# A change to a kernel

A Trainium2 kernel in raw Bass. Each change is traced through the code before it is run; then its result is given, and at the end why.

## The inputs

From the reference program:

~~~python
D_MODEL = 2048
BATCH = 1
SEQ = 256
DEPTH = 2
DIFF_HEADS = 8
DIFF_QK_DIM = 64
DIFF_V_DIM = 128
DIFF_WIDTH = DIFF_HEADS * DIFF_V_DIM
MLA_HEADS = 8
MLA_Q_RANK = 512
MLA_KV_RANK = 512
MLA_NOPE_DIM = 128
MLA_ROPE_DIM = 64
MLA_V_DIM = 128
MLA_WIDTH = MLA_HEADS * MLA_V_DIM
MIX_WIDTH = DIFF_WIDTH + MLA_WIDTH
IN_SIZES = (
    DIFF_HEADS * 2 * DIFF_QK_DIM,
    DIFF_HEADS * 2 * DIFF_QK_DIM,
    DIFF_WIDTH,
    DIFF_WIDTH,
    MLA_Q_RANK,
    MLA_KV_RANK,
    MLA_ROPE_DIM,
    MLA_WIDTH,
)
IN_WIDTH = sum(IN_SIZES)
ROPE_THETA = 10000.0
NUM_BUCKETS = 32
MAX_DISTANCE = 128
BLOCK_Q = 128
EPS = 1e-6
NEG_INF = -1e30
DEPTH_2 = 1
N_MEM = 256
D_MIX = D_MODEL
D_CONV = 3 * D_MIX // 8
D_POOL = 3 * D_MIX // 8
D_XATT = D_MIX // 4
CONV_HEAD_DIM = 128
CONV_HEADS = D_CONV // CONV_HEAD_DIM
CONV_WIDTH = 3
POOL_WINDOWS = (2, 4, 8, 16)
POOL_GROUPS = len(POOL_WINDOWS)
POOL_GROUP_DIM = D_POOL // POOL_GROUPS
XATT_HEADS = 4
XATT_HEAD_DIM = D_XATT // XATT_HEADS
def setup_inputs(seed=0):
    out = dict(first_inputs(seed))
    for name, value in second_inputs(seed + 1).items():
        if name != "x":
            out[name + "_2"] = value
    return out
def setup_inputs(seed=0):
    import zlib
    import numpy as np
    out = dict(_drawn_inputs(seed))
    spreads = {}
    factors = {'diff_subln_g': 5.209,
     'mla_q_norm_g': 8.0,
     'mla_kv_norm_g': 8.0,
     'g_mem_2': 8.0,
     'ffn_conv_b_2': 22.634,
     'pool_scale_2': 7.294,
     'g_ffn_2': 4.304}
    for name, (base, spread) in spreads.items():
        noise = np.random.default_rng([zlib.crc32(name.encode()), seed]).standard_normal(out[name].shape)
        drawn = base * np.exp(spread * noise) if base else spread * noise
        out[name] = __import__('jax').numpy.asarray(drawn.astype(out[name].dtype))
    for name, factor in factors.items():
        out[name] = (out[name] * factor).astype(out[name].dtype)
    return out
~~~

## The kernel

This version passes the check below. Parts that the changes do not touch are left out, as marked.

~~~python
import math
from contextlib import ExitStack
import numpy as np
import concourse.bass as bass
from concourse import mybir
from concourse.alu_op_type import AluOpType as ALU
F32 = mybir.dt.float32
F32R = mybir.dt.float32r
BF16 = mybir.dt.bfloat16
I32 = mybir.dt.int32
ACT = mybir.ActivationFunctionType
AX_X = mybir.AxisListType.X
P = 128
SEQ = 256
T = SEQ // P
D = 2048
KT = D // P
LAYERS = 2
# ... lines 19 to 21 left out
HEADS = 8
DQ = 64
DV = 128
NOPE, ROPE = 128, 64
RANK = 512
WIDTH = HEADS * DV
# ... lines 28 to 48 left out
FT = D_FF // P
# ... lines 50 to 60 left out
C_MEM, C_LAYER = 2, 28
# ... lines 62 to 73 left out
TURNS_PRO = -2
WARM = 11
TB_PRO = TURNS_PRO
# ... lines 77 to 97 stand in the diff
X_SCORE = [41, 44, 47, 50]
# ... lines 99 to 152 left out
    first = {0: [3], 1: [4], 2: [5], 3: [6], 4: [7], 5: [8], 6: [9], 7: [10], 8: [11, 12], 9: [13, 14]}
# ... lines 154 to 166 left out
    ident = np.eye(P, dtype=np.float32)
# ... lines 168 to 189 left out
def build(nc, dram, out):
# ... lines 191 to 199 left out
    with ctx:
        def sb(name, shape, dt=F32, stack=ctx):
            return stack.enter_context(nc.sbuf_tensor("sb_" + name, shape, dt))
        def sem(name):
            return ctx.enter_context(nc.semaphore(name))
        ident = sb("ident", [P, P])
# ... lines 206 to 216 left out
        par = sb("par", [P, G_ALL + 2 * T])
# ... lines 218 to 224 stand in the diff
        newton_v = sb("newton_v", [P, 16])
        newton_t = sb("newton_t", [P, 16])
        junk = sb("junk", [P, 512], BF16)
        sumsq_o = sb("sumsq_o", [P, HEADS * T])
# ... lines 229 to 232 left out
        acc = ctx.enter_context(nc.psum_tensor("acc", [P, 4, 512], F32))
        aux = ctx.enter_context(nc.psum_tensor("aux", [P, 4, 512], F32))
        tb = aux[:, 0, :]
        sc1, sc0 = aux[:, 1, :], aux[:, 2, :]
        pv = aux[:, 3, :]
# ... lines 238 to 242 left out
        tb_filled, tb_free = sem("tb_filled"), sem("tb_free")
# ... lines 244 to 260 left out
        x_squared, c_squared, o_squared = sem("x_squared"), sem("c_squared"), sem("o_squared")
        c_rstd, ckv_scaled = sem("c_rstd"), sem("ckv_scaled")
        x_normed = sem("x_normed")
        roped, pool_step = sem("roped"), sem("pool_step")
        scores_ready, row_max, exps_done = sem("scores_ready"), sem("row_max"), sem("exps_done")
        probs_ready, rsum_ready = sem("probs_ready"), sem("rsum_ready")
        pv_filled, pv_free = sem("pv_filled"), sem("pv_free")
        z_silu, gated = sem("z_silu"), sem("gated")
# ... lines 269 to 311 left out
        def round_unit(act, quads, j, unstaged=0, size=UNIT):
# ... lines 313 to 315 left out
            act.activation(w_hi[:, j % RING, 0:size], stage[:, j % RING, 0:size], ACT.Copy).then_inc(hi_ready, 1)
# ... lines 317 to 333 left out
        def product_rows(pe, base, j, lhs, k0, nk, n, pair, first, last, before_tile1=None):
# ... lines 335 to 394 left out
        def evacuated(eng, pairs, c):
            eng.wait_ge(acc_free[c % 2], pairs + (c // 2 + 1))
# ... lines 397 to 409 left out
        def turn(pe, use, src, bank=0, ahead=0, blocks=4):
            if not (isinstance(use, int) and use <= ahead):
                pe.wait_ge(tb_free, use - ahead)
            for i in range(blocks):
                mm = pe.transpose(aux[:, bank, i * P:(i + 1) * P], src(i), ident[:, :])
            mm.then_inc(tb_filled, 1)
        def x_block(c, t):
            return lambda i: x[:, t, (4 * c + i) * P:(4 * c + i + 1) * P]
        def turn_scale(dve, use, split, gains, slot=0, bank=0, blocks=blocks4):
# ... lines 419 to 421 left out
            dve.tensor_tensor(blocks(turn_f32[:, slot, :]), blocks(aux[:, bank, :]), wide(gains, 512 // gains.shape[1]),
                              ALU.mult)\
               .then_inc(tb_free, 1)
        def turn_round(act, use, dst, slot=0, blocks=blocks4):
            act.wait_ge(tb_free, use + 1)
            act.activation(dst, blocks(turn_f32[:, slot, :]), ACT.Copy).then_inc(turn_hi, 1)
# ... lines 428 to 431 left out
        def turn_round_plain(act, use, dst, gain):
            act.wait_ge(tb_filled, use + 1)
            act.activation(dst, blocks4(tb), ACT.Copy, scale=gain).then_inc(turn_hi, 1)
        def turn_rest_plain(dve, turned, dst_hi, dst_lo, gain):
            dve.wait_ge(turn_hi, turned + 1)
            dve.scalar_tensor_tensor(out=dst_lo, in0=blocks4(tb), scalar=gain, in1=dst_hi.bitcast(F32),
                                     op0=ALU.mult, op1=ALU.subtract).then_inc(tb_free, 1)
        def rsqrt(step, dve, y, s, n, mean_of, done=None):
# ... lines 440 to 460 left out
        def x_rstd(step, dve, squares, done=None):
# ... lines 462 to 464 left out
        def square_x(step, act, c, tiles=range(T)):
            for t in tiles:
                step(act.activation(junk[:, :], x[:, t, c * 512:(c + 1) * 512], ACT.Square,
                                    accum_out=sumsq_x[:, t, c:c + 1]))
# ... lines 469 to 473 left out
        b1 = lambda name, shape, dt=F32: sb(name, shape, dt, block1)
        qa = b1("qa", [P, T, WIDTH])
        kz = b1("kz", [P, T, 2 * WIDTH])
# ... lines 477 to 479 left out
        causal = b1("causal", [P, 2 * P])
        query_scale = b1("query_scale", [P, T])
        rope = b1("rope", [P, T, ROPE])
# ... lines 483 to 495 stand in the diff
        qkv_hi = mT[:, 0:4, :, :].rearrange("p k h t -> p (k h t)").rearrange("p (s n) -> p s n", n=UNIT)
# ... lines 497 to 501 left out
        diff_query = lambda h: flat_qa[:, h * SEQ:(h + 1) * SEQ]
        diff_output_of = lambda h, t: flat_qa[:, h * SEQ + t * DV:h * SEQ + (t + 1) * DV]
# ... lines 504 to 506 left out
        value_of = lambda h, t: kvb[:, 1, t * WIDTH + h * DV:t * WIDTH + (h + 1) * DV]
# ... lines 508 to 510 left out
        kr = kz[:, :, 512:512 + ROPE]
        kr_tmp = kz[:, :, 576:576 + ROPE // 2]
        kr2 = kz[:, :, 640:640 + 2 * ROPE]
        q_tmp = kz[:, :, 512:640].rearrange("p a (h e) -> p a h e", e=ROPE // 2)
        key_sum = qb[:, 0, 2 * RANK:2 * RANK + SEQ]
        key_fold = qb[:, 1, 2 * RANK:2 * RANK + ROPE]
# ... lines 517 to 678 left out
        with nc.Block() as block:
            @block.sync
            def _(sp):
# ... lines 682 to 794 left out
                for t, ready, count, cols in ((0, final_last, 2, slice(2 * 512, D)), (0, final_row, 2, slice(0, 2 * 512)),
# ... lines 796 to 798 left out
                    sp.dma_start(by_token(out)[:, t, cols], x[:, t, cols]).then_inc(stored, 16)
                sp.wait_ge(stored, 96)
            @block.gpsimd
            def _(pool):
# ... lines 803 to 814 left out
                pool.dma_start(ident[:, :], dram["c_ident"]).then_inc(consts_loaded, 16)
# ... lines 816 to 824 left out
                for layer in range(LAYERS):
                    pairs = layer * (C_LAYER // 2) + C_MEM // 2
# ... lines 827 to 834 stand in the diff
                        step(pool.tensor_tensor(dst, again(kr[:, t, :], 2), by_head(cos, 2, 2), ALU.mult))
                        step(pool.tensor_tensor(tmp, kr[:, t, h2:ROPE], sin, ALU.mult))
# ... lines 837 to 840 left out
                    for t in range(T):
# ... lines 842 to 851 left out
                        last = pool.tensor_tensor(dst[:, :, :, h2:ROPE], dst[:, :, :, h2:ROPE], q_tmp, ALU.add)
                        if t == 0:
                            step(last)
# ... lines 855 to 861 stand in the diff
                pool.dma_start(mkv[:, :, :], kv_dram).then_inc(mix_loaded, 16)
# ... lines 863 to 873 left out
            def _(pe):
# ... lines 875 to 922 left out
                for layer in range(LAYERS):
                    base = layer * U_LAYER + U_MEM
                    pairs = layer * (C_LAYER // 2) + C_MEM // 2
                    tb0 = layer * TB_LAYER + TB_PRO
                    gain0 = layer * GAIN_LAYER + TURNS_PRO
                    pv0 = layer * PV_LAYER
                    head0 = layer * HEAD_LAYER
# ... lines 930 to 937 stand in the diff
                        pe.matmul(pv[:, first:first + P], tile_(0), val(0), start=True, stop=False)
                        pe.matmul(pv[:, first:first + P], tile_(1), val(1), start=False, stop=True)
# ... lines 940 to 968 stand in the diff
                                               key_of(2 * p + i)[:, 0:keys], start=first, stop=not first)
# ... lines 970 to 976 left out
                        rotated(0, 1, SEQ, False)
# ... lines 978 to 999 stand in the diff
                        return lambda i: output_of(4 * (g - 2) + i, t)
# ... lines 1001 to 1058 left out
                    for u, (kind, i, c) in enumerate(QKV):
# ... lines 1060 to 1073 left out
                        if kind == "seven0":
                            if u == QKV_FIRST_SEVEN[0]:
                                pe.wait_ge(mixed_ready, QKV_MIXED * (layer + 1))
                                if layer > 0:
                                    pe.wait_ge(tb_free, tb0 + 2)
                                    pe.wait_ge(row_max, head0)
                                    pe.wait_ge(pv_free, pv0)
# ... lines 1081 to 1086 left out
                    for u in range(32):
# ... lines 1088 to 1105 left out
                            product_latent_cols(pe, base, U_QKV + u, 0 if u < 24 else 4, c % 2)
# ... lines 1107 to 1134 stand in the diff
                            turn(pe, tb0 + use, lambda i: qb[:, t, j * RANK + i * P:j * RANK + (i + 1) * P])
                    for u in range(32):
                        c, i = u // 8, u % 8
                        if i == 0:
# ... lines 1139 to 1152 stand in the diff
                        c, i = u // 8, u % 8
# ... lines 1154 to 1162 stand in the diff
                            evacuated(pe, pairs, C_OUT + c - 1)
                            turn(pe, tb0 + (X_TB + 2 * (c - 1) + i - 2), x_block(c - 1, i - 2))
# ... lines 1165 to 1172 left out
                def pool_matmul(g):
                    pe.wait_ge(pooled_ready, 3 if g else 2)
                    if g == 0:
                        pe.wait_ge(pool_zeroed, 4)
                        pe.wait_ge(tb_free, TB2 + 4)
# ... lines 1178 to 1181 left out
                    bank = pv if g == 1 else tb
                    for group, pieces in enumerate(POOL_PIECES):
                        first_channel = 0
                        for tile_, p0, n in pieces:
                            if tile_ // 2 == g:
                                col = (tile_ % 2) * SEQ
# ... lines 1188 to 1194 left out
                def cross_heads(u):
                    for h in range(XHEADS):
                        sc = sc1 if h % 2 == 0 else sc0
                        if u == X_SCORE[h]:
                            pe.wait_ge(queries_ready, 1 + h // 2)
                            if h == 0:
                                pe.wait_ge(tb_free, TB2 + 4)
# ... lines 1202 to 1347 left out
            def _(act):
                act.dma_start(par[:, 0:G_ALL], dram["par"]).then_inc(par_loaded, 16)
                def round_raw(g, dst, first_gain, loaded, done):
                    act.wait_ge(loaded[g], 16)
                    for k in range(2 * g, 2 * g + 2):
                        act.activation(dst[:, k, 0, :], raw_T[:, k, :], ACT.Copy,
                                       scale=par[:, first_gain + k:first_gain + k + 1]).then_inc(done, 1)
# ... lines 1355 to 1357 left out
                act.activation(w_hi[:, 0, 0:512], stage[:, 0, 0:512], ACT.Copy).then_inc(first_hi, 1)
# ... lines 1359 to 1361 left out
                act.activation(w_hi[:, 0, 512:UNIT], stage[:, 0, 512:UNIT], ACT.Copy).then_inc(hi_ready, 1)
# ... lines 1363 to 1381 left out
                for layer in range(LAYERS):
                    quads = layer * (U_LAYER // RING) + U_MEM // RING
                    pairs = layer * (C_LAYER // 2) + C_MEM // 2
                    tb0 = layer * TB_LAYER + TB_PRO
                    pv0 = layer * PV_LAYER
                    head0 = layer * HEAD_LAYER
# ... lines 1388 to 1395 left out
                    def copy_bank(use, dst, src=tb):
                        act.wait_ge(tb_filled, tb0 + (use + 1))
                        act.activation(dst, src, ACT.Copy).then_inc(tb_free, 1)
                    def exps(h, parts):
                        act.wait_ge(row_max, head0 + (h + 1))
                        for col, n, r in parts:
                            ins = act.activation(s[:, col:col + n], s[:, col:col + n], ACT.Exp,
                                                 bias=neg_max[:, r:r + 1], accum_out=row_sum[:, r:r + 1])
# ... lines 1404 to 1431 stand in the diff
                                                 scale=inv_sum[:, r:r + 1])
# ... lines 1433 to 1443 stand in the diff
                            evacuated(act, pairs, C_Z + c)
                            z = kz[:, :, c * 512:(c + 1) * 512]
# ... lines 1446 to 1455 left out
                    for u in range(U_QKV):
                        if u - 4 in QKV_LAST_SEVEN:
                            third = QKV_LAST_SEVEN.index(u - 4) + 1
                            multiplied(act, quads * 4, u - 1)
                            act.activation(qkv_part(2 * third, 0), m_first, ACT.Copy).then_inc(m_copied, 1)
# ... lines 1461 to 1488 left out
                    def copy_cols(u, chunk, dst):
                        multiplied(act, quads * 4, U_QKV + u)
                        pair = chunk % 2
                        act.activation(dst, acc[:, 2 * pair:2 * pair + 2, 0:SEQ], ACT.Copy).then_inc(acc_free[pair], 1)
# ... lines 1493 to 1498 left out
                    for u in range(32):
# ... lines 1500 to 1508 left out
                        if u == 18:
                            act.wait_ge(c_rstd, layer + 1)
                            for t in range(T):
                                ckv = qb[:, t, RANK:2 * RANK]
                                ins = act.activation(ckv, ckv, ACT.Copy, scale=rstd_c[:, T + t:T + t + 1])
# ... lines 1514 to 1528 stand in the diff
                            for t in range(T):
                                c_step(act.activation(junk[:, :], qb[:, t, j * RANK:(j + 1) * RANK], ACT.Square,
                                                      accum_out=sumsq_c[:, T * j + t:T * j + t + 1]))
# ... lines 1532 to 1534 left out
                    for u in range(32):
                        if u == 0:
# ... lines 1537 to 1546 stand in the diff
                        rounded(U_QKV + 64 + u)
# ... lines 1548 to 1555 left out
                        if layer == 0 and c > 0 and 4 <= i < 7 and 3 * (c - 1) + i - 4 < 8:
                            part, t = divmod(3 * (c - 1) + i - 4, 2)
                            act.wait_ge(mem_rows[part], 16)
                            m_step(act.activation(junk[:, :], mem[:, t, part * 512:(part + 1) * 512], ACT.Square,
                                                  accum_out=sumsq_m[:, t, part:part + 1]))
# ... lines 1561 to 1565 left out
                def cross_heads(u):
                    for h in range(XHEADS):
# ... lines 1568 to 1579 left out
                        if u == X_OUT[h] + 1:
                            act.wait_ge(xo_filled, h + 1)
                            act.activation(mT[:, 12 + h, 0, :], pv[:, 0:SEQ], ACT.Copy).then_inc(xo_hi, 1)
                def pool_round(u):
                    if u - 1 in POOL_OUT:
                        g = POOL_OUT.index(u - 1)
                        act.wait_ge(pool_scaled, g + 1)
                        act.activation(mT[:, 6 + 2 * g:8 + 2 * g, 0, :], pool_f[:, :, :], ACT.Copy).then_inc(pool_hi, 1)
# ... lines 1588 to 1697 left out
            def _(dve):
# ... lines 1699 to 1733 left out
                for j in range(U_MEM):
# ... lines 1735 to 1745 left out
                    if j == 6:
                        dve.wait_ge(bias_filled, 1)
                        dve.tensor_tensor(bias_e, sc1[0:HEADS, 0:SEQ + P], future, ALU.add).then_inc(bias_read, 1)
                        for l in range(LAYERS):
                            for i in range(2):
                                ins = dve.tensor_tensor_reduce(out=dot_tmp, in0=lam_raw[:, l, 2 * i, :],
                                                               in1=lam_raw[:, l, 2 * i + 1, :], scale=1.0, scalar=0.0,
                                                               op0=ALU.mult, op1=ALU.add,
                                                               accum_out=dots[:, 2 * l + i:2 * l + i + 1])
# ... lines 1755 to 1766 left out
                for layer in range(LAYERS):
                    base = layer * U_LAYER + U_MEM
                    pairs = layer * (C_LAYER // 2) + C_MEM // 2
                    tb0 = layer * TB_LAYER + TB_PRO
                    gain0 = layer * GAIN_LAYER + TURNS_PRO
                    turn0 = layer * TURN_LAYER + TURNS_PRO
                    head0 = layer * HEAD_LAYER
# ... lines 1774 to 1777 left out
                            rest_unit(dve, base, j + LEAD)
# ... lines 1779 to 1809 stand in the diff
                                                 op0=ALU.mult, op1=ALU.add)
                        step(dve.scalar_tensor_tensor(out=two(s[:, 2 * SEQ:3 * SEQ]), in0=aux[:, 1:3, SEQ:SEQ + P],
                                                      scalar=query_scale[:, 0:1], in1=again(causal[:, P:2 * P], 2),
# ... lines 1813 to 1822 stand in the diff
                        if g < 2:
                            o = flat_qa.rearrange("p (h t d) -> p h t d", h=HEADS, t=T)[:, 4 * g:4 * g + 4, t, :]
# ... lines 1825 to 1831 stand in the diff
                        if u in MLA_SCORE:
                            mla_max(MLA_SCORE[u])
# ... lines 1834 to 1894 left out
                    for u in range(32):
# ... lines 1896 to 1900 left out
                        if u == 17:
# ... lines 1902 to 1911 stand in the diff
                            rest(U_QKV + u)
# ... lines 1913 to 1915 left out
                        if u in C_TURN:
                            j, t, use = C_TURN[u]
                            if j == 0:
                                turn_scale(dve, tb0 + use, gain0 + (2 + 2 * j + t), gain_c[:, 4 * j:4 * j + 4])
                            turn_rest(dve, turn0 + (2 + 2 * j + t), token_part(mT, j, t, 0), token_part(mT, j, t, 1))
# ... lines 1921 to 1928 stand in the diff
                            dve.wait_ge(o_squared, layer * (2 * HEADS) + 2 * HEADS)
                            rsqrt(step, dve, rstd_o[:, :], sumsq_o[:, :], HEADS * T, DV)
# ... lines 1931 to 2313 left out
~~~

## The check

Each version is built for the chip and then run in the instruction-level simulator with its race detector on. The run must end, and the outputs must be finite and agree with the reference within bounds. A version can fail by a data race, a semaphore race, a deadlock, NaN or inf, wrong values, a read of memory that it has not written, or a refusal by the build. The simulator fills memory that was never written with NaN and refuses most reads of bytes that still belong to an earlier tile.

## Change 1, to the kernel above

~~~diff
--- before.py
+++ after.py
@@ -77,21 +77,25 @@
 BY_PARTS = 4
 MEM_UNITS = [(0, 0), (1, 0)] + [(c, k) for c in range(2) for k in range(1, 8)]
 MEM_END = [MEM_UNITS.index((c, 7)) for c in range(2)]
-TB_LAYER = 30
+TB_LAYER = 26
 GAIN_LAYER = 12
 TURN_LAYER = 20
-DIFF_TB = [2, 3, 4, 7, 8, 10, 12, 13]
-C_TURN = {10: (0, 0, 5), 11: (0, 1, 6), 19: (1, 0, 9), 21: (1, 1, 11)}
-QR_TB = 14
-KEY_HEAD = 4
-GATE_TURN = {12: (0, 0, 16), 13: (0, 1, 17), 20: (1, 0, 18), 21: (1, 1, 19), 28: (2, 0, 20), 29: (2, 1, 21),
-             36: (3, 0, 22), 37: (3, 1, 23)}
-X_TB = 24
-MLA_PAIRS = HEADS // 2
+PAIRS_OF_HEADS = HEADS // 2
+DIFF_TB = [2, 3, 6, 9]
+DIFF_PV = [0, 2, 5, 7]
+DIFF_MAX = {1: 0, 9: 1, 25: 3}
+DIFF_MIX = {5: 0, 13: 1, 21: 2, 29: 3}
+C_TURN = {13: (0, 0, 4), 14: (0, 1, 5), 20: (1, 0, 7), 21: (1, 1, 8)}
+QR_TB = 10
+KEY_AT, KEY_PV = 20, 4
+GATE_TURN = {12: (0, 0, 12), 13: (0, 1, 13), 20: (1, 0, 14), 21: (1, 1, 15), 28: (2, 0, 16), 29: (2, 1, 17),
+             36: (3, 0, 18), 37: (3, 1, 19)}
+X_TB = 20
+MLA_PV = 9
 MLA_SCORE = {3: 0, 11: 1, 19: 2, 27: 3}
 MLA_TURN = {10: 0, 18: 1, 26: 2, 30: 3}
 MLA_OUT = {11: 0, 19: 1, 27: 2, 31: 3}
-HEAD_LAYER, PV_LAYER = HEADS + MLA_PAIRS, 2 * HEADS + 2 * MLA_PAIRS
+HEAD_LAYER, PV_LAYER = 2 * PAIRS_OF_HEADS, MLA_PV + 2 * PAIRS_OF_HEADS
 QUERY_COLS, KEY_COLS = {18 + n: n for n in range(4)}, {24 + n: n for n in range(4)}
 C_QUERY, C_ROPE, C_KEY, C_VALUE, C_Z, C_OUT = 9, 13, 14, 18, 20, 24
 FIRST_FFN_STEPS, FFN_STEPS, SEVEN_STEPS = 13, 7, 12
@@ -218,7 +222,7 @@
         rstd_m, sumsq_m2 = par[:, G_ALL:G_ALL + T], par[:, G_ALL + T:G_ALL + 2 * T]
         diff_scale = sumsq_m2
         turn_f32 = sb("turn_f32", [P, 2, 512])
-        kT = turn_f32[:, 1, 0:SEQ]
+        kT = turn_f32[:, 1, :].rearrange("p (h k) -> p h k", h=2)
         sumsq_x = sb("sumsq_x", [P, T, 4])
         sumsq2 = sb("sumsq2", [P, T])
         rstd = sb("rstd", [P, T])
@@ -483,13 +487,13 @@
         subln_l = b1("subln_l", [P, 1])
         qrT = b1("qrT", [P, HEADS // 2, SEQ])
         krT = b1("krT", [P, SEQ])
-        s = b1("s", [P, 3 * SEQ])
+        s = b1("s", [P, 6 * SEQ])
         pT = b1("pT", [P, 2, 3 * P])
         lam_l = b1("lam_l", [P, 1])
-        neg_max = b1("neg_max", [P, 4])
-        row_sum = b1("row_sum", [P, 4])
-        inv_sum = b1("inv_sum", [P, 4])
-        mix_f = b1("mix_f", [P, 2])
+        neg_max = b1("neg_max", [P, 8])
+        row_sum = b1("row_sum", [P, 8])
+        inv_sum = b1("inv_sum", [P, 8])
+        mix_f = b1("mix_f", [P, 4])
         sumsq_c = b1("sumsq_c", [P, 4])
         rstd_c = b1("rstd_c", [P, 4])
         dots = b1("dots", [P, 2 * LAYERS])
@@ -827,8 +831,8 @@
                     step = Steps(pool, pool_step, layer * 19)
                     h2 = ROPE // 2
                     by_head = lambda ap, a, b: ap.unsqueeze(1).unsqueeze(1).broadcast_to([P, a, b, ap.shape[1]])
-                    pool.wait_ge(pv_free, layer * PV_LAYER + (2 * KEY_HEAD + 2))
-                    pool.wait_ge(tb_filled, layer * TB_LAYER + (TB_PRO + DIFF_TB[5] + 1))
+                    pool.wait_ge(pv_free, layer * PV_LAYER + (KEY_PV + 1))
+                    pool.wait_ge(tb_filled, layer * TB_LAYER + (TB_PRO + DIFF_TB[2] + 1))
                     for t in range(T):
                         cos, sin = rope[:, t, 0:h2], rope[:, t, h2:ROPE]
                         dst, tmp = kr2[:, t, :].rearrange("p (a e) -> p a e", a=2), kr_tmp[:, t, :]
@@ -855,7 +859,7 @@
                         else:
                             last.then_inc(roped, 1)
                     assert step.n == 19
-                pool.wait_ge(row_max, (LAYERS - 1) * HEAD_LAYER + HEADS)
+                pool.wait_ge(row_max, (LAYERS - 1) * HEAD_LAYER + PAIRS_OF_HEADS)
                 pool.dma_start(gain_mid, dram["final_norm_g"].partition_broadcast(P)).then_inc(gmid_loaded, 16)
                 evacuated(pool, PAIRS2, -2)
                 evacuated(pool, PAIRS2, -1)
@@ -930,8 +934,9 @@
                     def turn_weights(n, cols):
                         if n > 0:
                             pe.wait_ge(pv_free, pv0 + n)
-                        for i, col in enumerate(cols):
-                            mm = pe.transpose(pv[:, i * P:(i + 1) * P], s[:, col:col + P], ident[:, :])
+                        for i, bank in ((0, sc0), (1, pv)):
+                            for j, col in enumerate(cols(i)):
+                                mm = pe.transpose(bank[:, j * P:(j + 1) * P], s[:, col:col + P], ident[:, :])
                         mm.then_inc(pv_filled, 1)
                     def weighted(head, first, val):
                         tile_ = lambda i: pT[:, head, i * P:(i + 1) * P]
@@ -940,29 +945,37 @@
                         return pe.matmul(pv[:, first + P:first + 2 * P], tile_(2), val(0), start=True, stop=True)
                     def outputs(n, val):
                         pe.wait_ge(pv_free, pv0 + n)
-                        weighted(0, 0, val).then_inc(pv_filled, 1)
-                    def diff_scores(h):
-                        pe.wait_ge(tb_free, tb0 + (DIFF_TB[h] + 1))
-                        if h > 0:
-                            pe.wait_ge(row_max, head0 + h)
-                        for col, q, keys in ((0, 1, SEQ), (SEQ, 0, P)):
-                            for m, bank in ((0, sc1), (1, sc0)):
-                                e = slice(m * DQ, (m + 1) * DQ)
-                                mm = pe.matmul(bank[:, col:col + keys], diff_query(h)[e, q * P:(q + 1) * P],
-                                               kT[e, 0:keys], start=True, stop=True)
-                        mm.then_inc(scores_ready, 1)
-                    def diff_turn_weights(h):
-                        pe.wait_ge(probs_ready, layer * HEADS + (h + 1))
-                        turn_weights(2 * h, (0, P, 2 * SEQ))
-                    def diff_outputs(h):
-                        outputs(2 * h + 1, lambda k: kz[:, k, WIDTH + h * DV:WIDTH + (h + 1) * DV])
+                        for i in range(2):
+                            mm = weighted(i, i * SEQ, lambda k: val(i, k))
+                        mm.then_inc(pv_filled, 1)
+                    def diff_scores(p):
+                        pe.wait_ge(tb_free, tb0 + (DIFF_TB[p] + 1))
+                        if p > 0:
+                            pe.wait_ge(row_max, head0 + p)
+                        def scores(bank, col, h, m, q, keys):
+                            e = slice(m * DQ, (m + 1) * DQ)
+                            return pe.matmul(bank[:, col:col + keys], diff_query(2 * p + h)[e, q * P:(q + 1) * P],
+                                             kT[e, h, 0:keys], start=True, stop=True)
+                        scores(sc1, 0, 0, 0, 1, SEQ)
+                        scores(tb, SEQ, 1, 1, 1, SEQ)
+                        for h in range(2):
+                            scores(sc1, SEQ + h * P, h, 0, 0, P)
+                            scores(sc0, SEQ + h * P, h, 1, 0, P)
+                        scores(tb, 0, 1, 0, 1, SEQ)
+                        scores(sc0, 0, 0, 1, 1, SEQ).then_inc(scores_ready, 1)
+                    def diff_turn_weights(p):
+                        pe.wait_ge(probs_ready, layer * PAIRS_OF_HEADS + (p + 1))
+                        turn_weights(DIFF_PV[p], lambda i: (2 * i * SEQ, 2 * i * SEQ + P, (4 + i) * SEQ))
+                    def diff_outputs(p):
+                        outputs(DIFF_PV[p] + 1,
+                                lambda i, k: kz[:, k, WIDTH + (2 * p + i) * DV:WIDTH + (2 * p + i + 1) * DV])
                     def mla_scores(p):
                         if p == 0:
                             evacuated(pe, pairs, C_KEY + 2)
                             evacuated(pe, pairs, C_KEY + 3)
                             pe.wait_ge(tb_free, tb0 + QR_TB + 2)
-                            pe.wait_ge(pv_free, pv0 + 2 * HEADS)
-                        pe.wait_ge(row_max, head0 + (HEADS + p))
+                            pe.wait_ge(pv_free, pv0 + MLA_PV)
+                        pe.wait_ge(row_max, head0 + (PAIRS_OF_HEADS + p))
                         def without_position(col, q, keys, first):
                             for i, bank in ((0, sc1), (1, sc0)):
                                 mm = pe.matmul(bank[:, col:col + keys], query_of(2 * p + i)[:, q * P:(q + 1) * P],
@@ -978,22 +991,15 @@
                         rotated(SEQ, 0, P, True)
                         without_position(SEQ, 0, P, False).then_inc(scores_ready, 1)
                     def mla_turn_weights(p):
-                        pe.wait_ge(rsum_ready, layer * MLA_PAIRS + (p + 1))
-                        pe.wait_ge(pv_free, pv0 + (2 * HEADS + 2 * p))
-                        for i, bank in ((0, sc0), (1, pv)):
-                            for n, col in enumerate((i * SEQ, i * SEQ + P, 2 * SEQ + i * P)):
-                                mm = pe.transpose(bank[:, n * P:(n + 1) * P], s[:, col:col + P], ident[:, :])
-                        mm.then_inc(pv_filled, 1)
+                        pe.wait_ge(rsum_ready, layer * PAIRS_OF_HEADS + (p + 1))
+                        turn_weights(MLA_PV + 2 * p, lambda i: (i * SEQ, i * SEQ + P, 2 * SEQ + i * P))
                     def mla_outputs(p):
                         if p == 0:
                             evacuated(pe, pairs, C_VALUE)
                             evacuated(pe, pairs, C_VALUE + 1)
-                        pe.wait_ge(pv_free, pv0 + (2 * HEADS + 2 * p + 1))
-                        for i in range(2):
-                            mm = weighted(i, i * SEQ, lambda k: value_of(2 * p + i, k))
-                        mm.then_inc(pv_filled, 1)
-                    def diff_block(h):
-                        return lambda i: kz[:, i, h * DV:(h + 1) * DV]
+                        outputs(MLA_PV + 2 * p + 1, lambda i, k: value_of(2 * p + i, k))
+                    def diff_block(p):
+                        return lambda i: kz[:, i % 2, (2 * p + i // 2) * DV:(2 * p + i // 2 + 1) * DV]
                     def gated_block(g, t):
                         if g < 2:
                             return lambda i: diff_output_of(4 * g + i, t)
@@ -1107,28 +1113,30 @@
                         else:
                             product_rows(pe, base, U_QKV + u, mT, (0 if u < 24 else 4) + 2 * i, 2, 512, c % 2,
                                          i == 0, i == 1)
-                        h, r = u // 4, u % 4
+                        p, r = u // 8, u % 8
                         if u == 0:
                             pe.wait_ge(m_free, 2 * (layer + 1))
                             pe.wait_ge(qkv_scaled, 4 * layer + 2)
                         if u == 5:
                             pe.wait_ge(qkv_scaled, 4 * layer + 4)
                         if r == 0:
-                            if h > 0:
-                                diff_turn_weights(h - 1)
-                            turn(pe, tb0 + DIFF_TB[h], diff_block(h), blocks=2)
+                            if p > 0:
+                                diff_turn_weights(p - 1)
+                            turn(pe, tb0 + DIFF_TB[p], diff_block(p))
                         if r == 1:
-                            if h == KEY_HEAD + 1:
-                                pe.wait_ge(pv_free, pv0 + (2 * KEY_HEAD + 1))
-                                evacuated(pe, pairs, 8)
-                                for t in range(T):
-                                    pe.matmul(pv[:, 3 * P + t * ROPE:3 * P + (t + 1) * ROPE],
-                                              key_sum[:, t * P:(t + 1) * P], key_fold, start=True, stop=True)
-                            if h > 0:
-                                diff_outputs(h - 1)
-                            diff_scores(h)
+                            if p > 0:
+                                diff_outputs(p - 1)
+                            diff_scores(p)
+                        if u == KEY_AT:
+                            pe.wait_ge(pv_free, pv0 + KEY_PV)
+                            evacuated(pe, pairs, 8)
+                            for t in range(T):
+                                mm = pe.matmul(pv[:, t * ROPE:(t + 1) * ROPE], key_sum[:, t * P:(t + 1) * P], key_fold,
+                                               start=True, stop=True)
+                            mm.then_inc(pv_filled, 1)
                         if u in C_TURN:
                             j, t, use = C_TURN[u]
+                            pe.wait_ge(row_max, head0 + (p + 1))
                             evacuated(pe, pairs, 6 + j)
                             if j == 1:
                                 pe.wait_ge(ckv_scaled, layer + 1)
@@ -1139,14 +1147,13 @@
                             banks_free(pe, pairs, C_Z + c)
                         product_rows(pe, base, U_QKV + 32 + u, xT, 2 * i, 2, 512, c % 2, i == 0, i == 7)
                         if u == 0:
-                            diff_turn_weights(HEADS - 1)
+                            diff_turn_weights(PAIRS_OF_HEADS - 1)
                             pe.wait_ge(roped, layer + 1)
                             turn(pe, tb0 + QR_TB, lambda i: qr[:, i % 2, (i // 2) * P:(i // 2 + 1) * P])
                         if u == 1:
-                            pe.wait_ge(pv_free, pv0 + (2 * HEADS - 1))
                             for t in range(T):
-                                pe.transpose(pv[:, (2 + t) * P:(3 + t) * P], kr2[:, t, :], ident[:, :])
-                            diff_outputs(HEADS - 1)
+                                pe.transpose(sc1[:, t * P:(t + 1) * P], kr2[:, t, :], ident[:, :])
+                            diff_outputs(PAIRS_OF_HEADS - 1)
                             turn(pe, tb0 + (QR_TB + 1), lambda i: qr[:, i % 2, (2 + i // 2) * P:(3 + i // 2) * P])
                         z_heads(u)
                     for u in range(32):
@@ -1154,9 +1161,9 @@
                         if i == 0:
                             banks_free(pe, pairs, C_OUT + c)
                         if u in (0, 6):
-                            pe.wait_ge(tb_free, tb0 + (22 if u == 0 else 23))
+                            pe.wait_ge(tb_free, tb0 + (18 if u == 0 else 19))
                         product_rows(pe, base, U_QKV + 64 + u, mT, 2 * i, 2, 512, c % 2, i == 0, i == 7,
-                                     (lambda: pe.wait_ge(tb_free, tb0 + 24)) if u == 6 else None)
+                                     (lambda: pe.wait_ge(tb_free, tb0 + 20)) if u == 6 else None)
                         if u < 8:
                             z_heads(32 + u)
                         if c > 0 and i in (2, 3):
@@ -1404,28 +1411,28 @@
                         ins.then_inc(exps_done, 1)
                     def copy_weights(n):
                         act.wait_ge(pv_filled, pv0 + (n + 1))
-                        if n < 2 * HEADS:
-                            act.activation(pT[:, 0, :], pv[:, 0:3 * P], ACT.Copy).then_inc(pv_free, 1)
-                        else:
-                            act.activation(pT[:, :, :], aux[:, 2:4, 0:3 * P], ACT.Copy).then_inc(pv_free, 1)
-                    def diff_output(h):
-                        act.wait_ge(pv_filled, pv0 + (2 * h + 2))
-                        for t, col, r in ((1, 0, 0), (0, P, 2)):
+                        act.activation(pT[:, :, :], aux[:, 2:4, 0:3 * P], ACT.Copy).then_inc(pv_free, 1)
+                    def diff_output(p):
+                        act.wait_ge(pv_filled, pv0 + (DIFF_PV[p] + 2))
+                        tiles = [(i, t, i * SEQ + (1 - t) * P, 2 * i + 4 * (1 - t)) for i in range(2) for t in (1, 0)]
+                        for i, t, col, r in tiles:
+                            n = T * (2 * p + i) + t
                             o_step(act.activation(junk[:, 0:P], pv[:, col:col + P], ACT.Square,
-                                                  scale=inv_sum[:, r:r + 1],
-                                                  accum_out=sumsq_o[:, T * h + t:T * h + t + 1]))
-                        for t, col, r in ((1, 0, 0), (0, P, 2)):
-                            ins = act.activation(diff_output_of(h, t), pv[:, col:col + P], ACT.Copy,
+                                                  scale=inv_sum[:, r:r + 1], accum_out=sumsq_o[:, n:n + 1]))
+                        for i, t, col, r in tiles:
+                            ins = act.activation(diff_output_of(2 * p + i, t), pv[:, col:col + P], ACT.Copy,
                                                  scale=inv_sum[:, r:r + 1])
-                        if h == KEY_HEAD:
-                            for t in range(T):
-                                ins = act.activation(kr[:, t, :], pv[:, 3 * P + t * ROPE:3 * P + (t + 1) * ROPE], ACT.Copy,
-                                                     scale=rstd[:, t:t + 1])
-                        if h == HEADS - 1:
-                            ins = act.activation(krT[:, :], pv[:, 2 * P:4 * P], ACT.Copy)
+                        if p == PAIRS_OF_HEADS - 1:
+                            ins = act.activation(krT[:, :], sc1[:, 0:SEQ], ACT.Copy)
+                        ins.then_inc(pv_free, 1)
+                    def key_rows():
+                        act.wait_ge(pv_filled, pv0 + (KEY_PV + 1))
+                        for t in range(T):
+                            ins = act.activation(kr[:, t, :], pv[:, t * ROPE:(t + 1) * ROPE], ACT.Copy,
+                                                 scale=rstd[:, t:t + 1])
                         ins.then_inc(pv_free, 1)
                     def mla_output(p):
-                        act.wait_ge(pv_filled, pv0 + (2 * HEADS + 2 * p + 2))
+                        act.wait_ge(pv_filled, pv0 + (MLA_PV + 2 * p + 2))
                         for i, t, r in ((0, 1, 0), (0, 0, 2), (1, 1, 1), (1, 0, 3)):
                             col = i * SEQ + (1 - t) * P
                             ins = act.activation(output_of(2 * p + i, t), pv[:, col:col + P], ACT.Copy,
@@ -1433,11 +1440,11 @@
                         ins.then_inc(pv_free, 1)
                     def z_heads(u):
                         if u in MLA_TURN:
-                            copy_weights(2 * HEADS + 2 * MLA_TURN[u])
+                            copy_weights(MLA_PV + 2 * MLA_TURN[u])
                         if u in MLA_OUT:
                             mla_output(MLA_OUT[u])
                         if u - 1 in MLA_SCORE:
-                            exps(HEADS + MLA_SCORE[u - 1],
+                            exps(PAIRS_OF_HEADS + MLA_SCORE[u - 1],
                                  ((0, SEQ, 0), (SEQ, SEQ, 1), (2 * SEQ, P, 2), (2 * SEQ + P, P, 3)))
                         if u > 0 and u % 8 == 0:
                             c = u // 8 - 1
@@ -1514,15 +1521,17 @@
                             ins.then_inc(ckv_scaled, 1)
                         if u == 1:
                             scale_qkv(5)
-                        h, r = u // 4, u % 4
+                        p, r = u // 8, u % 8
                         if r == 0:
-                            if h > 0:
-                                copy_weights(2 * (h - 1))
-                            copy_bank(DIFF_TB[h], kT, tb[:, 0:SEQ])
-                        if r == 1 and h > 0:
-                            diff_output(h - 1)
+                            if p > 0:
+                                copy_weights(DIFF_PV[p - 1])
+                            copy_bank(DIFF_TB[p], turn_f32[:, 1, :])
+                        if r == 1 and p > 0:
+                            diff_output(p - 1)
                         if r == 2:
-                            exps(h, ((0, SEQ, 0), (SEQ, SEQ, 1), (2 * SEQ, P, 2), (2 * SEQ + P, P, 3)))
+                            exps(p, [(n * SEQ, SEQ, n) for n in range(4)] + [(4 * SEQ + n * P, P, 4 + n) for n in range(4)])
+                        if u == KEY_AT:
+                            key_rows()
                         if u in (8, 16):
                             j = u // 8 - 1
                             evacuated(act, pairs, 6 + j)
@@ -1537,10 +1546,10 @@
                             copy_rows(31, C_VALUE + 1, value_rows(1))
                         rounded(U_QKV + 32 + u)
                         if u == 0:
-                            copy_weights(2 * (HEADS - 1))
+                            copy_weights(DIFF_PV[-1])
                             copy_bank(QR_TB, qrT[:, 0:2, :].rearrange("p a k -> p (a k)"))
                         if u == 1:
-                            diff_output(HEADS - 1)
+                            diff_output(PAIRS_OF_HEADS - 1)
                             copy_bank(QR_TB + 1, qrT[:, 2:4, :].rearrange("p a k -> p (a k)"))
                         z_heads(u)
                     for u in range(32):
@@ -1779,31 +1788,33 @@
                     def from_last_key(h, keys):
                         last = bias[:, h, keys - 1:keys]
                         return bass.AP(tensor=last.tensor, offset=last.offset, ap=[last.ap[0], [0, 2], [-1, keys]])
-                    def diff_max(h):
-                        dve.wait_ge(scores_ready, head0 + (h + 1))
+                    def diff_max(p):
+                        dve.wait_ge(scores_ready, head0 + (p + 1))
                         two = lambda ap: ap.rearrange("p (m k) -> p m k", m=2)
-                        dve.scalar_tensor_tensor(out=two(s[:, 0:2 * SEQ]), in0=aux[:, 1:3, 0:SEQ],
-                                                 scalar=diff_scale[:, 1:2],
-                                                 in1=from_last_key(h, SEQ), op0=ALU.mult, op1=ALU.add)
-                        step(dve.scalar_tensor_tensor(out=two(s[:, 2 * SEQ:3 * SEQ]), in0=aux[:, 1:3, SEQ:SEQ + P],
-                                                      scalar=diff_scale[:, 0:1], in1=from_last_key(h, P),
-                                                      op0=ALU.mult, op1=ALU.add))
-                        dve.tensor_reduce(neg_max[:, 0:2], two(s[:, 0:2 * SEQ]), AX_X, ALU.max)
-                        step(dve.tensor_reduce(neg_max[:, 2:4], two(s[:, 2 * SEQ:3 * SEQ]), AX_X, ALU.max))
+                        for h, scores, q, first, keys in ((0, aux[:, 1:3, 0:SEQ], 1, 0, SEQ), (1, two(tb), 1, 2 * SEQ, SEQ),
+                                                          (0, aux[:, 1:3, SEQ:SEQ + P], 0, 4 * SEQ, P),
+                                                          (1, aux[:, 1:3, SEQ + P:2 * SEQ], 0, 5 * SEQ, P)):
+                            ins = dve.scalar_tensor_tensor(out=two(s[:, first:first + 2 * keys]), in0=scores,
+                                                           scalar=diff_scale[:, q:q + 1],
+                                                           in1=from_last_key(2 * p + h, keys), op0=ALU.mult, op1=ALU.add)
+                        step(ins)
+                        four = lambda ap: ap.rearrange("p (m k) -> p m k", m=4)
+                        dve.tensor_reduce(neg_max[:, 0:4], four(s[:, 0:4 * SEQ]), AX_X, ALU.max)
+                        step(dve.tensor_reduce(neg_max[:, 4:8], four(s[:, 4 * SEQ:6 * SEQ]), AX_X, ALU.max))
                         dve.tensor_scalar(neg_max[:, :], neg_max[:, :], -1.0, None, ALU.mult).then_inc(row_max, 1)
-                    def diff_weights(h):
-                        dve.wait_ge(exps_done, head0 + (h + 1))
+                    def diff_weights(p):
+                        dve.wait_ge(exps_done, head0 + (p + 1))
                         step(dve.reciprocal(inv_sum[:, :], row_sum[:, :]))
                         pairs_of = lambda ap, i: ap[:, :].rearrange("p (t m) -> p t m", m=2)[:, :, i]
                         step(dve.scalar_tensor_tensor(out=mix_f[:, :], in0=pairs_of(row_sum, 0), scalar=lam_l[:, 0:1],
                                                       in1=pairs_of(inv_sum, 1), op0=ALU.mult, op1=ALU.mult))
-                        dve.scalar_tensor_tensor(out=s[:, 0:SEQ], in0=s[:, SEQ:2 * SEQ], scalar=mix_f[:, 0:1],
-                                                 in1=s[:, 0:SEQ], op0=ALU.mult, op1=ALU.add)
-                        dve.scalar_tensor_tensor(out=s[:, 2 * SEQ:2 * SEQ + P], in0=s[:, 2 * SEQ + P:3 * SEQ],
-                                                 scalar=mix_f[:, 1:2], in1=s[:, 2 * SEQ:2 * SEQ + P],
-                                                 op0=ALU.mult, op1=ALU.add).then_inc(probs_ready, 1)
+                        for n, (first, keys) in enumerate(((0, SEQ), (2 * SEQ, SEQ), (4 * SEQ, P), (5 * SEQ, P))):
+                            ins = dve.scalar_tensor_tensor(out=s[:, first:first + keys], in0=s[:, first + keys:first + 2 * keys],
+                                                           scalar=mix_f[:, n:n + 1], in1=s[:, first:first + keys],
+                                                           op0=ALU.mult, op1=ALU.add)
+                        ins.then_inc(probs_ready, 1)
                     def mla_max(p):
-                        dve.wait_ge(scores_ready, head0 + (HEADS + p + 1))
+                        dve.wait_ge(scores_ready, head0 + (PAIRS_OF_HEADS + p + 1))
                         two = lambda ap: ap.rearrange("p (m k) -> p m k", m=2)
                         dve.scalar_tensor_tensor(out=two(s[:, 0:2 * SEQ]), in0=aux[:, 1:3, 0:SEQ],
                                                  scalar=query_scale[:, 1:2], in1=again(causal[:, :], 2),
@@ -1813,10 +1824,10 @@
                                                       op0=ALU.mult, op1=ALU.add))
                         dve.tensor_reduce(neg_max[:, 0:2], two(s[:, 0:2 * SEQ]), AX_X, ALU.max)
                         step(dve.tensor_reduce(neg_max[:, 2:4], two(s[:, 2 * SEQ:3 * SEQ]), AX_X, ALU.max))
-                        dve.tensor_scalar(neg_max[:, :], neg_max[:, :], -1.0, None, ALU.mult).then_inc(row_max, 1)
+                        dve.tensor_scalar(neg_max[:, 0:4], neg_max[:, 0:4], -1.0, None, ALU.mult).then_inc(row_max, 1)
                     def mla_sums(p):
-                        dve.wait_ge(exps_done, head0 + (HEADS + p + 1))
-                        dve.reciprocal(inv_sum[:, :], row_sum[:, :]).then_inc(rsum_ready, 1)
+                        dve.wait_ge(exps_done, head0 + (PAIRS_OF_HEADS + p + 1))
+                        dve.reciprocal(inv_sum[:, 0:4], row_sum[:, 0:4]).then_inc(rsum_ready, 1)
                     def gate_outputs(g, t):
                         dve.wait_ge(z_silu, layer * 4 + (g + 1))
                         z = kz[:, t, g * 512:(g + 1) * 512].rearrange("p (h d) -> p h d", h=4)
@@ -1825,7 +1836,7 @@
                             r = rstd_o[:, :].rearrange("p (h t) -> p h t", t=T)[:, 4 * g:4 * g + 4, t]
                             step(dve.tensor_tensor(o, o, wide(r, DV), ALU.mult))
                         else:
-                            dve.wait_ge(pv_free, layer * PV_LAYER + (2 * HEADS + 4 * (g - 1)))
+                            dve.wait_ge(pv_free, layer * PV_LAYER + (MLA_PV + 4 * (g - 1)))
                             o = kvb[:, 0, :].rearrange("p (h t d) -> p h t d", h=HEADS, t=T)[:, 4 * (g - 2):4 * (g - 1), t, :]
                         dve.tensor_tensor(o, o, z, ALU.mult).then_inc(gated, 1)
                     def z_heads(u):
@@ -1902,10 +1913,10 @@
                             multiplied(dve, base, U_QKV + 17)
                             step(dve.tensor_copy(key_sum, acc[:, 0, SEQ:2 * SEQ]))
                             dve.tensor_tensor(key_sum, acc[:, 0, 0:SEQ], key_sum, ALU.add).then_inc(acc_free[0], 1)
-                            diff_max(4)
-                        if u % 4 == 3:
-                            diff_weights(u // 4)
-                        if u in (19, 21):
+                            diff_max(2)
+                        if u in DIFF_MIX:
+                            diff_weights(DIFF_MIX[u])
+                        if u in (20, 21):
                             j, t, use = C_TURN[u]
                             turn_scale(dve, tb0 + use, gain0 + (2 + 2 * j + t), gain_c[:, 4 * j:4 * j + 4])
                         if u != 16:
@@ -1921,8 +1932,8 @@
                         if u == 20:
                             dve.wait_ge(c_rstd, layer + 1)
                             step(dve.tensor_scalar(query_scale[:, :], rstd_c[:, 0:T], MLA_SCALE, None, ALU.mult))
-                        if u % 4 == 1 and u != 17:
-                            diff_max(u // 4)
+                        if u in DIFF_MAX:
+                            diff_max(DIFF_MAX[u])
                     for u in range(32):
                         rest(U_QKV + 32 + u)
                         if u == 2:
~~~

### Trace

1. The diff, hunk by hunk.
- Constants: diff heads go in pairs. New are `PAIRS_OF_HEADS`, `DIFF_PV`, `DIFF_MAX`, `DIFF_MIX`, `KEY_AT`, `KEY_PV`, `MLA_PV`; changed are `DIFF_TB`, `TB_LAYER` 26, `HEAD_LAYER` 8, `PV_LAYER` 17.
- `kT` takes all of `turn_f32` slot 1, as [P,2,256].
- `s` grows to 6*SEQ; `neg_max`, `row_sum`, `inv_sum` to 8; `mix_f` to 4.
- GpSimd: waits on `pv_free`, `tb_filled`, `row_max`.
- TensorE: weights turn into sc0 and pv; scores use sc1, sc0 and tb; the key matmul moves to u=20 with its own pv use; `kr2` turns into sc1.
- ScalarE: `copy_weights`, `diff_output`, new `key_rows`, `exps`.
- VectorE: `diff_max`, `diff_weights`, MLA slices, schedule.

2. tb counts. TensorE's order is use 2 (u=0), 3 (u=8), 4, 5 (u=13, 14), 6 (u=16), 7, 8 (u=20, 21), 9 (u=24), 10, 11 (QR), gates 12..19, x turns 20..25, then 26 and 27 as the next layer's 0 and 1. From 2 to 27 is 26, equal to `TB_LAYER`. The output waits 18, 19 and 20 are the old 22, 23, 24 less four. The counts close.

3. pv counts. Weights and outputs take 0,1 (u=8, 9); 2,3 (u=16, 17); key 4 (u=20); 5,6 (u=24, 25); 7,8 (u=32, 33). This is `DIFF_PV` = [0,2,5,7] and `MLA_PV` = 9. Four MLA pairs add 8, giving 17. `gate_outputs` for g=2 waits 9+4=13, the output of MLA pair 1, so heads 0..3 are done; g=3 waits 17. `row_max` gets 4+4=8 per layer. `o_step` runs 4 squares × 4 pairs = 16 = `2 * HEADS`, matching the `o_squared` wait.

4. tb now holds scores, yet `copy_bank` has already given its `tb_free`. Can the next turn overwrite them? The turn at u=8 comes after `diff_turn_weights(0)`, whose `probs_ready` wait follows VectorE's `diff_max(0)`. u=16, 24 and 32 are alike. The turns at u=13, 14 carry `row_max, head0 + 2`, and u=20, 21 carry `head0 + 3`. Every overwrite has a wait. `diff_scores` itself waits `tb_free, DIFF_TB[p] + 1`, so ScalarE has read the keys from tb.

5. sc0 receives turned weights. `turn_weights(0)` at u=8 follows `probs_ready` 1, hence the reads by `diff_max(0)`. At u=9 `diff_outputs(0)` waits `pv_free` 1, the copy of `aux[:, 2:4, 0:3 * P]`, and only then does `diff_scores(1)` write sc0. At u=33 the `kr2` transposes go to sc1, whose last reader is `diff_max(3)`, before `probs_ready` 4. `krT` is copied before use 8's `pv_free`, and `mla_scores(0)` waits `pv0 + MLA_PV` = 9. Ordered.

6. Row tiles in one bank. The scores contract partitions 0:64 for m=0 and 64:128 for m=1. The PSUM page of the Trainium skill warns that two row tiles may not write one bank × quadrant together. sc1 takes only m=0 and sc0 only m=1. tb takes both: `scores(tb, SEQ, 1, 1, 1, SEQ)` second and `scores(tb, 0, 1, 0, 1, SEQ)` seventh. Four matmuls stand between: sc1, sc0, sc1, sc0. The first sc0 one uses the same row tile as tb's m=1 write, and two more m=0 ones go ahead of the second tb write. The TensorE page of the Trainium skill states that matmuls start and complete in program order with about 4 ns between differing tiles. For overlap, tb's m=1 matmul would have to run while a later m=1 matmul and its successors have already been streamed. The fourth, of 128 columns, needs the rows that the second, of 256 columns, holds; the sixth again needs those rows, and the seventh starts after it. The second has therefore finished streaming two uses of its rows earlier. This separates them in practice, though no semaphore stands there. A residual risk of B.

7. Score layout. s holds h0m0, h0m1, h1m0, h1m1 at 0..3 × 256, then four blocks of 128 from 1024; the end is 1536 = 6*SEQ. `two(tb)` gives m=0 at 0 and m=1 at 256, where the matmuls put them. In sc1 and sc0, `SEQ + h * P` is read as `SEQ:SEQ + P` for h=0 and `SEQ + P:2 * SEQ` for h=1. The `four` views give maxima 0..3 and 4..7, the indices of `exps`. `pairs_of` on 8 columns gives h0q1, h1q1, h0q0, h1q0, and the mix loop uses starts 0, 512, 1024, 1280 in that order. The turned columns for i=1 are 512, 640, 1280: the mixed blocks. Output scale `2 * i + 4 * (1 - t)` gives 0, 4, 2, 6, the m=0 sums. Each VectorE score instruction has one PSUM tensor input, the other in SBUF, which is legal.

8. Rewrites of statistics. Does `diff_weights(1)` change `inv_sum` under `diff_output(0)`? It waits `exps_done` 2, from ScalarE at u=10, after `diff_output(0)` at u=9. Does `diff_max(1)` overwrite s under the transposes of pair 0? It waits `scores_ready` 2, behind them on TensorE. `neg_max` is also safe, since `exps(0)` precedes `probs_ready` 1. Copying `kT` for p waits a turn issued behind scores p-1. No race.

9. Sources of pair 0. `diff_block(0)` reads key heads 0 and 1 for both tiles after `qkv_scaled` +2; the old code read head 1 at u=4 under the same wait. Head 1's queries are now read at u=1, where formerly this was u=5 after +4. Does +4 cover them? Which parts raise `qkv_scaled` is left out; queries get their per-row scale in `diff_scale`, so they may need none from that semaphore, but the printed lines do not settle it. Values are read first at u=9, after the +4 wait at u=5. An open point, with no fault shown.

10. Key rows. At u=20 TensorE waits `pv_free` 4, from ScalarE's u=17, and `evacuated(pe, pairs, 8)`, from VectorE's u=17. ScalarE's `key_rows` waits `pv_filled` 5. `kr` lies over key head 4 and `kr2` over head 5; both were turned in use 6 at u=16. GpSimd waits `pv_free` 5 and use 6's `tb_filled`. `roped` is awaited at u=32. The writer of `key_fold` is left out.

11. Progress. VectorE u=5 needs exps from u=2. u=13 needs exps(1) from u=10, and TensorE's turn there needs `row_max` 2 from u=9. VectorE u=17 runs `diff_max(2)` after the key evacuation, and TensorE has issued those scores at u=17. At VectorE u=20, `turn_scale` precedes `rest(U_QKV + u)` and needs a turn behind product u=20. `rest_unit(dve, base, j + LEAD)` shows the remainders run ahead, so unit 20's is already made if `LEAD` is at least one. u=21 needs exps(2) from u=18; u=29 needs exps(3) from u=26. Latents j=0 are turned by u=14, before the query columns at u=18; j=1 by u=21, before the key columns at u=24. No cycle is found.

12. MLA and ends. It uses `s[:, 0:3 * SEQ]` and now slices `neg_max` and `inv_sum` to 0:4, so stale columns stay unread. The final gain load waits the last diff `row_max`, 8+4. Growth in SBUF is 3072 B for s plus 56 B; the total cannot be formed. VectorE step bases per layer, if any, are left out.

13. Weighing. No certain fault was met. The riskiest new access is the score data held in tb, closed by `pe.wait_ge(row_max, head0 + (p + 1))` and by `probs_ready`. Behind it stand the two row tiles in tb, kept apart only by matmul order, and the early queries of head 1. The forecast is a pass, with a data race as the first alternative.

Verdict before the run: it passes the check (chance of passing: 75 in 100).

### Result

The version failed with a data race.

~~~text
PsumBankConflict: PSUM bank conflict (core 0): PE WRITE(aux) and the earlier PE WRITE(aux) both use PSUM bank 4, partitions 0-31, and nothing orders them: the earlier instruction is PE instruction #862 and engine PE is only synchronized with PE instructions through #848. PSUM collision: two Tensor Engine matmuls from different row tiles (stationary operands at SBUF partitions 64 and 0, tiling mode 64x128) write the same PSUM bank quadrant (partitions 0-127 and 0-127) without ordering. The PE array runs different row tiles of one tiling mode concurrently; on trn2 this is NRT error 1004 (PSUM_COLLISION) at 4 or more fp32 columns per matmul and silently wrong sums at 1-2 columns.
Prior Instruction I-2210 :  PE Matmult out=[dt.float32@aux_set+256:[[2048, 128], [1, 256]]] in=[dt.float32@sb_turn_f32_set+66304:[[1024, 64], [1, 256]], dt.float32@sb_qa_set+131456:[[2048, 64], [1, 128]]] start_tensor_calc=True stop_tensor_calc=True tile_size=(64, 128) tile_position=(64, 0) 
Current Instruction I-2215 :  PE Matmult out=[dt.float32@aux_set:[[2048, 128], [1, 256]]] in=[dt.float32@sb_turn_f32_set+768:[[1024, 64], [1, 256]], dt.float32@sb_qa_set+384:[[2048, 64], [1, 128]]] start_tensor_calc=True stop_tensor_calc=True tile_size=(64, 128) tile_position=(0, 0) 
~~~

## Trying a fix

Step 6 already names this pair: I-2210 is `scores(tb, SEQ, 1, 1, 1, SEQ)`, row tile 64, and I-2215 is `scores(tb, 0, 1, 0, 1, SEQ)`, row tile 0, both in bank 4 for pair 0. The repair tried here puts a completion wait between them; matmul order supplies none.

~~~diff
--- before.py
+++ after.py
@@ -270,4 +270,5 @@
         probs_ready, rsum_ready = sem("probs_ready"), sem("rsum_ready")
         pv_filled, pv_free = sem("pv_filled"), sem("pv_free")
+        tb_scored = sem("tb_scored")
         z_silu, gated = sem("z_silu"), sem("gated")
         rb_ready, rb_filled = sem("rb_ready"), sem("rb_filled")
@@ -958,8 +959,9 @@
                                              kT[e, h, 0:keys], start=True, stop=True)
                         scores(sc1, 0, 0, 0, 1, SEQ)
-                        scores(tb, SEQ, 1, 1, 1, SEQ)
+                        scores(tb, SEQ, 1, 1, 1, SEQ).then_inc(tb_scored, 1)
                         for h in range(2):
                             scores(sc1, SEQ + h * P, h, 0, 0, P)
                             scores(sc0, SEQ + h * P, h, 1, 0, P)
+                        pe.wait_ge(tb_scored, layer * PAIRS_OF_HEADS + (p + 1))
                         scores(tb, 0, 1, 0, 1, SEQ)
                         scores(sc0, 0, 0, 1, 1, SEQ).then_inc(scores_ready, 1)
~~~

The increment sits on the m=1 matmul itself, so TensorE waits for its completion before m=0 enters tb. The count is four per layer, and each later increment follows the previous wait, so neither a semaphore race nor a deadlock arises. sc1 and sc0 each keep one row tile. One more semaphore is taken, and the total is not printed. The run stopped at pair 0 of layer 0, so later pairs and the key rows could still hide a fault. Chance of passing: 77 in 100.

The patched version passed the check.

The run confirms that a completion wait between the two tb writes removes the reported conflict and that nothing else fails the check; the patched version was not run on a chip. The patch cures the fault. The second tb matmul, and whatever TensorE issues behind it, may no longer start before the first tb matmul has completed, and the patch takes one more semaphore. Every packing of the change stays, and the printed code shows no other place to mend.

## Why change 1 failed

The deciding rule stands in the message and in the Trainium skill's PSUM page: different row tiles may not write one bank at the same time, even in different columns, and software must synchronize them. Before the change, `((0, sc1), (1, sc0))` gave each map, hence each row tile, its own bank within `diff_scores`. Whether these two writes, four matmuls apart, would overlap on a chip was not run.

The trace in hindsight. Step 6 found the exact pair, bank and row tiles, then closed it with "This separates them in practice, though no semaphore stands there." It assumed that four matmuls between are enough, and put array timing in the place of the synchronization that the rule asks for. The printed `diff_scores` has only the `tb_free` and `row_max` waits, both ahead of the first tb write.

Its row count was right: of the matmuls between, two use partitions 0 to 63 and two use 64 to 127. The inference from it was not: that later matmuls reuse the rows says at most that the earlier one has finished streaming, not that its writes to PSUM have drained. Step 13 then ranked the tb `row_max` cover as the riskiest access and put this conflict behind it.

Its other open points, such as head 1's early queries, are unchanged in the patched version, which passed.

To carry over. When a change packs matmuls of one tiling mode with stationary operands at different start partitions into one PSUM bank quadrant, look for a completion wait or an explicit drain between the two writes; disjoint columns and a few matmuls between them are no substitute.
